# Dilation-16 attention group rewritten on 64×64 class blocks: packed scores, transposes, value products, mask, and the reload of the softmax statistics

A Trainium2 kernel in Tile, reviewed for correctness before it was run.

## The reference

~~~python
import jax, jax.numpy as jnp
from jax import lax
import numpy as np
D_MODEL = 1024
BATCH = 1
SEQ = 1024
DEPTH = 2
N_MIXERS = 2
N_ATTN_LAYERS = (DEPTH + 1) // 2
N_HGRN_LAYERS = DEPTH // 2
ATTN_HEAD_DIM = 64
ATTN_HEADS = D_MODEL // ATTN_HEAD_DIM
DILATED_PATTERNS = ((128, 1), (512, 4), (2048, 16))
N_GROUPS = len(DILATED_PATTERNS)
ROPE_THETA = 10000.0
HGRN_EXPAND = 128
HGRN_HEADS = D_MODEL // HGRN_EXPAND
HGRN_DK = HGRN_EXPAND
HGRN_DV = D_MODEL // HGRN_HEADS
HGRN_CHUNK = 64
D_FF = 4 * D_MODEL
LN_EPS = 1e-5
RMS_EPS = 1e-6
DEEPNORM_ALPHA = (2 * DEPTH) ** 0.25
DEEPNORM_BETA = (8 * DEPTH) ** -0.25
kernel_name = 'hybrid_dilated_attn_hgrn2_deepnorm'
F32 = jnp.float32
def layer_norm(x, g, b):
    xf = x.astype(F32)
    mu = jnp.mean(xf, axis=-1, keepdims=True)
    var = jnp.mean(jnp.square(xf - mu), axis=-1, keepdims=True)
    return ((xf - mu) * lax.rsqrt(var + LN_EPS) * g.astype(F32) + b.astype(F32)).astype(x.dtype)
def rotary(x, pos):
    e = x.shape[-1]
    half = e // 2
    inv = ROPE_THETA ** (-jnp.arange(half, dtype=F32) * (2.0 / e))
    ang = pos.astype(F32)[:, None] * inv[None, :]
    cos = jnp.cos(ang)[None, :, None, :]
    sin = jnp.sin(ang)[None, :, None, :]
    xf = x.astype(F32)
    x1, x2 = xf[..., :half], xf[..., half:]
    return jnp.concatenate([x1 * cos - x2 * sin, x2 * cos + x1 * sin], axis=-1).astype(x.dtype)
def dilated_window_attention(q, k, v, window, dilation):
    B, S, H, E = q.shape
    blk = window // dilation
    span = dilation * blk
    s_pad = -(-S // span) * span
    n = s_pad // dilation
    nb = n // blk
    pad = ((0, 0), (0, s_pad - S), (0, 0), (0, 0))
    def to_blocks(t):
        t = jnp.pad(t, pad).reshape(B, n, dilation, H, E).transpose(0, 2, 1, 3, 4)
        return t.reshape(B * dilation, nb, blk, H, E)
    def with_prev(t):
        prev = jnp.pad(t, ((0, 0), (1, 0), (0, 0), (0, 0), (0, 0)))[:, :-1]
        return jnp.concatenate([prev, t], axis=2)
    qb, kb, vb = to_blocks(q), to_blocks(k), to_blocks(v)
    kk, vv = with_prev(kb), with_prev(vb)
    s = jnp.einsum('znqhe,znkhe->znhqk', qb, kk).astype(F32) * (E ** -0.5)
    qi = jnp.arange(blk)[:, None]
    kj = jnp.arange(2 * blk)[None, :]
    dist = qi + blk - kj
    in_band = (dist >= 0) & (dist <= blk)
    kabs = jnp.arange(nb)[:, None, None] * blk + kj[None] - blk
    valid = in_band[None] & (kabs >= 0)
    s = jnp.where(valid[None, :, None], s, -jnp.inf)
    m = jnp.max(s, axis=-1, keepdims=True)
    p = jnp.exp(s - m)
    l = jnp.sum(p, axis=-1, keepdims=True)
    o = jnp.einsum('znhqk,znkhe->znqhe', (p / l).astype(v.dtype), vv)
    lse = (m + jnp.log(l))[..., 0].transpose(0, 1, 3, 2)
    def from_blocks(t):
        t = t.reshape(B, dilation, n, *t.shape[3:]).swapaxes(1, 2)
        return t.reshape(B, s_pad, *t.shape[3:])[:, :S]
    return from_blocks(o), from_blocks(lse)
def dilated_attention_mixer(x, w_in, w_out):
    B, S, _ = x.shape
    proj = (x @ w_in).reshape(B, S, N_GROUPS, 3, ATTN_HEADS, ATTN_HEAD_DIM)
    pos = jnp.arange(S)
    outs, lses = [], []
    for g, (window, dilation) in enumerate(DILATED_PATTERNS):
        q = rotary(proj[:, :, g, 0], pos)
        k = rotary(proj[:, :, g, 1], pos)
        o, lse = dilated_window_attention(q, k, proj[:, :, g, 2], window, dilation)
        outs.append(o)
        lses.append(lse)
    wts = jax.nn.softmax(jnp.stack(lses, axis=0), axis=0)
    o = jnp.einsum('gbsh,gbshe->bshe', wts, jnp.stack(outs, axis=0).astype(F32))
    return o.reshape(B, S, ATTN_HEADS * ATTN_HEAD_DIM).astype(x.dtype) @ w_out
def forget_lower_bounds(lb_logits):
    c = jnp.cumsum(jax.nn.softmax(lb_logits.astype(F32), axis=0), axis=0)
    return c - c[0]
def hgrn2_mixer(x, w_in, w_out, norm_g, lb):
    B, S, _ = x.shape
    H, K, V, C = HGRN_HEADS, HGRN_DK, HGRN_DV, HGRN_CHUNK
    nc = S // C
    q_raw, f_raw, i_raw = jnp.split(x @ w_in, [H * K, 2 * H * K], axis=-1)
    z = f_raw.astype(F32)
    log_f = jnp.logaddexp(jnp.log(lb), jnp.log1p(-lb) + jax.nn.log_sigmoid(z))
    key = (1.0 - lb) * jax.nn.sigmoid(-z)
    q = jax.nn.silu(q_raw.astype(F32))
    v = i_raw.astype(F32)
    def chunks(t, d):
        return t.reshape(B, nc, C, H, d).transpose(0, 3, 1, 2, 4)
    q, key, log_f, v = chunks(q, K), chunks(key, K), chunks(log_f, K), chunks(v, V)
    b = jnp.cumsum(log_f, axis=3)
    q_dec = q * jnp.exp(b)
    k_dec = key * jnp.exp(-b)
    causal = jnp.tril(jnp.ones((C, C), dtype=bool))
    a = jnp.where(causal, jnp.einsum('bhcid,bhcjd->bhcij', q_dec, k_dec), 0.0)
    o_intra = jnp.einsum('bhcij,bhcje->bhcie', a, v)
    b_last = b[:, :, :, -1:, :]
    kv = jnp.einsum('bhcjd,bhcje->bhcde', key * jnp.exp(b_last - b), v)
    chunk_decay = jnp.exp(b_last[:, :, :, 0, :])
    def step(state, inp):
        dec, kv_c = inp
        return dec[..., None] * state + kv_c, state
    s0 = jnp.zeros((B, H, K, V), F32)
    _, states = lax.scan(step, s0, (jnp.moveaxis(chunk_decay, 2, 0), jnp.moveaxis(kv, 2, 0)))
    o_inter = jnp.einsum('bhcid,cbhde->bhcie', q_dec, states)
    o = (o_intra + o_inter).transpose(0, 2, 3, 1, 4).reshape(B, S, H, V)
    o = o * lax.rsqrt(jnp.mean(o * o, axis=-1, keepdims=True) + RMS_EPS) * norm_g.astype(F32).reshape(H, V)
    return o.reshape(B, S, H * V).astype(x.dtype) @ w_out
def squared_relu_mlp(x, w_up, w_down):
    return jnp.square(jax.nn.relu(x @ w_up)) @ w_down
def setup_inputs(seed: int = 0) -> dict:
    key = jax.random.key(seed)
    ks = jax.random.split(key, 13)
    d_attn_in = N_GROUPS * 3 * ATTN_HEADS * ATTN_HEAD_DIM
    d_attn_out = ATTN_HEADS * ATTN_HEAD_DIM
    d_hgrn_in = 2 * HGRN_HEADS * HGRN_DK + HGRN_HEADS * HGRN_DV
    d_hgrn_out = HGRN_HEADS * HGRN_DV
    nrm = lambda k, shape, scale: jax.random.normal(k, shape, F32) * scale
    return {
        'x': nrm(ks[0], (BATCH, SEQ, D_MODEL), 1.0),
        'attn_w_in': nrm(ks[1], (N_ATTN_LAYERS, D_MODEL, d_attn_in), D_MODEL ** -0.5),
        'attn_w_out': nrm(ks[2], (N_ATTN_LAYERS, d_attn_out, D_MODEL), d_attn_out ** -0.5 * DEEPNORM_BETA),
        'hgrn_w_in': nrm(ks[3], (N_HGRN_LAYERS, D_MODEL, d_hgrn_in), D_MODEL ** -0.5),
        'hgrn_w_out': nrm(ks[4], (N_HGRN_LAYERS, d_hgrn_out, D_MODEL), d_hgrn_out ** -0.5 * DEEPNORM_BETA),
        'hgrn_norm_g': 1.0 + nrm(ks[5], (N_HGRN_LAYERS, d_hgrn_out), 0.02),
        'lb_logits': nrm(ks[6], (DEPTH, HGRN_HEADS * HGRN_DK), 0.1),
        'ln_mix_g': 1.0 + nrm(ks[7], (DEPTH, D_MODEL), 0.02),
        'ln_mix_b': nrm(ks[8], (DEPTH, D_MODEL), 0.02),
        'ln_ffn_g': 1.0 + nrm(ks[9], (DEPTH, D_MODEL), 0.02),
        'ln_ffn_b': nrm(ks[10], (DEPTH, D_MODEL), 0.02),
        'ffn_w_up': nrm(ks[11], (DEPTH, D_MODEL, D_FF), D_MODEL ** -0.5),
        'ffn_w_down': nrm(ks[12], (DEPTH, D_FF, D_MODEL), D_FF ** -0.5 * DEEPNORM_BETA),
    }
def reference(x, attn_w_in, attn_w_out, hgrn_w_in, hgrn_w_out, hgrn_norm_g, lb_logits,
              ln_mix_g, ln_mix_b, ln_ffn_g, ln_ffn_b, ffn_w_up, ffn_w_down):
    lbs = forget_lower_bounds(lb_logits)
    for i in range(DEPTH):
        j = i // N_MIXERS
        if i % N_MIXERS == 0:
            y = dilated_attention_mixer(x, attn_w_in[j], attn_w_out[j])
        else:
            y = hgrn2_mixer(x, hgrn_w_in[j], hgrn_w_out[j], hgrn_norm_g[j], lbs[i])
        x = layer_norm(DEEPNORM_ALPHA * x + y, ln_mix_g[i], ln_mix_b[i])
        y = squared_relu_mlp(x, ffn_w_up[i], ffn_w_down[i])
        x = layer_norm(DEEPNORM_ALPHA * x + y, ln_ffn_g[i], ln_ffn_b[i])
    return x
_drawn_inputs = setup_inputs
def setup_inputs(seed=0):
    import zlib
    import numpy as np
    out = dict(_drawn_inputs(seed))
    spreads = {}
    factors = {'hgrn_norm_g': 60.239, 'lb_logits': 8.0}
    for name, (base, spread) in spreads.items():
        noise = np.random.default_rng([zlib.crc32(name.encode()), seed]).standard_normal(out[name].shape)
        drawn = base * np.exp(spread * noise) if base else spread * noise
        out[name] = __import__('jax').numpy.asarray(drawn.astype(out[name].dtype))
    for name, factor in factors.items():
        out[name] = (out[name] * factor).astype(out[name].dtype)
    return out
~~~

## The kernel before

This version passed the check below.

Parts that the change does not touch are left out, as marked.

~~~python
import math
from contextlib import ExitStack
import concourse.bass as bass
import concourse.tile as tile
from concourse import mybir
from concourse.masks import make_identity
from concourse._compat import with_exitstack
F32 = mybir.dt.float32
F32R = mybir.dt.float32r
U8 = mybir.dt.uint8
AF = mybir.ActivationFunctionType
ALU = mybir.AluOpType
AX = mybir.AxisListType
P = 128
D = 1024
S = 1024
NK = D // P
HD = 64
NPAIR = 8
DIL = (1, 4, 16)
GORD = (2, 1, 0)
NG = 3
FF = 4096
NFF = FF // P
ALPHA = 4 ** 0.25
LN_EPS = 1e-5
RMS_EPS = 1e-6
CH = 64
NCH = S // CH
NSLOT = 49
NPRE = 2
PREA = 3
SPILL = (6, 5)
NKA = (6, 7)
EARLY = (2, 0)
FIRSTW = {0: ((0, 3), (1, 3)), 1: ((0, 4), (1, 4)), 2: ((0, 5), (2, 0), (1, 5), (3, 0), (4, 0), (2, 1), (5, 0)),
          3: ((3, 1), (4, 1), (0, 6), (5, 1), (1, 6)), 4: ((0, 7),), 5: ((1, 7), (0, 8), (0, 9), (1, 8)),
          6: ((1, 9), (0, 10), (0, 11))}
NWARM = 24
NSUM = (0, 1, 2, 3, 5)
FIRSTO = (30, 34)
NAHEAD = 8
NSTAY = 4
LATE = ({1: 5, 4: 6, 8: 4, 11: 7}, {1: 4, 4: 5, 8: 6, 11: 7})
LOADUP = 6
SPLITUP = 3
HOLD = 5
LOADDN = 8
SPLITDN = 2
FIRSTDN = 3
SPLIT3 = 4
SHIFT = 4
LOADW = 8
SPLITW = 5
UNIT0 = 3
KEEP = {9: 2, 11: 3, 13: 4, 15: 5, 18: 6}
RESIDENT = 2
MIX = ((20, 21, 21, 24, 25, 28, 28, 30, 30, 32, 32, 34, 34, 35),
       (30, 31, 33, 34, 35, 38, 38, 40, 40, 42, 42, 44, 44, 45))
STATS = ((12, 13, 15), (22, 23, 25))
ROPES = ((-5, -3, -3, -1, 1, 2), (5, 7, 7, 9, 11, 11))
ROPES0 = ((-5, -2, -1, 2), (-4, 0, 1, 4))
OFFS = ((1, 3, 5, 7, 9, 11), (11, 13, 15, 17, 19, 22))
# ... lines 64 to 88 left out
):
    nc = tc.nc
    cp = ctx.enter_context(tc.tile_pool(name="cp", bufs=1))
    up = ctx.enter_context(tc.tile_pool(name="up", bufs=NSLOT))
    wp = ctx.enter_context(tc.tile_pool(name="wp", bufs=3))
    sp = ctx.enter_context(tc.tile_pool(name="sp", bufs=4))
    ps = ctx.enter_context(tc.tile_pool(name="ps", bufs=1, space=bass.MemoryType.PSUM))
    dp = ctx.enter_context(tc.tile_pool(name="dp", bufs=1, space=bass.MemoryType.DRAM))
    def U(name, dt=F32):
        return up.tile([P, 1024], dt, name=name, tag="u")
    def bank(tag, name):
        return ps.tile([P, 512], F32, name=name, tag=tag, bufs={"mm": 3, "s": 2, "pt": 2, "o": 1}[tag])
    def small(shape, name, bufs=4, dt=F32):
        return sp.tile(shape, dt, name=name, tag=name, bufs=bufs)
    act = nc.scalar.activation
    class in_order:
# ... lines 105 to 108 left out
        def __exit__(self, *_):
            before = {}
            for i in list(nc.cur_bb.bb.instructions)[self.first:]:
                if i.engine in self.engines:
                    if i.engine in before:
                        tc.add_manual_dep(i, before[i.engine], mybir.DependencyInfo(
# ... lines 115 to 118 left out
    def behind(i, names):
        for name in names:
            tc.add_manual_dep(i, name, mybir.DependencyInfo(
# ... lines 122 to 124 left out
    ident = cp.tile([P, P], F32, name="ident")
# ... lines 126 to 129 left out
    eps_ln = cp.tile([P, 1], F32, name="eps_ln")
    nc.gpsimd.memset(eps_ln, LN_EPS)
    eps_rms = cp.tile([P, 1], F32, name="eps_rms")
    nc.gpsimd.memset(eps_rms, RMS_EPS)
    one = cp.tile([P, 1], F32, name="one")
# ... lines 135 to 146 left out
    class XT:
        def __init__(self, name):
            self.hi = [U(name + "h", F32R) for _ in range(NK // 2)]
            self.lo = [U(name + "l", F32R) for _ in range(NK // 2)]
        def h(self, k, c=slice(0, 512)):
            return self.hi[k // 2][:, (k % 2) * 512 + c.start:(k % 2) * 512 + c.stop]
        def l(self, k, c=slice(0, 512)):
            return self.lo[k // 2][:, (k % 2) * 512 + c.start:(k % 2) * 512 + c.stop]
    def new_xT(half, name):
# ... lines 156 to 178 left out
    def ln_math(z, gB, bB, store=None, sums=False):
        mv = small([P, 2], "lnmv")
        if sums:
# ... lines 182 to 184 left out
            for i in range(2):
                junk = wp.tile([P, 512], F32, name="lnsq", tag="pts", bufs=4)
# ... lines 187 to 225 left out
    def ln_tr(t, z, xs):
        x_ = xs[t // 4]
        c = slice((t % 4) * P, (t % 4) * P + P)
        for j, pt in enumerate(z_tr(z)):
            put(x_.hi[2 * j:2 * j + 2], x_.lo[2 * j:2 * j + 2], pt, c)
    class Fast:
        def __init__(self, name):
# ... lines 233 to 246 left out
        def add(self, t, z):
            half, c = t // 4, slice((t % 4) * P, (t % 4) * P + P)
            first = not self.seen or self.seen[0] == half
            self.seen.append(half)
            v, g = nc.vector, nc.gpsimd
            p0, p1 = z_tr(z)
            def scratch(n):
                return wp.tile([P, 512], F32, name=f"fs{n}", tag="p" if n % 2 else "pts", bufs=3 if n % 2 else 4)
# ... lines 255 to 259 left out
            else:
                put_("22", p1)
            if first:
                a, b = ("11", "21") if half == 0 else ("12", "22")
                act(self.keep(a, t), p0, AF.Copy)
                act(self.keep(b, t), p1, AF.Copy)
                return
            t1, t2, t3, t4 = (scratch(n) for n in (1, 2, 3, 4))
            if half == 1:
                w12 = scratch(0)
                act(w12, p0, AF.Copy)
                g.tensor_sub(t1, w12, self.keep("11", t))
                v.tensor_sub(t3, p1, w12)
# ... lines 273 to 295 left out
    def attention(pre, hc):
# ... lines 297 to 304 left out
        ORDA = (2, 1, 6, 7, 4, 5, 3)
        seq = [(gi, i, j) for gi in range(len(groups)) for i in ORDA for j in range(3)]
        L, R = slice(0, 512), slice(512, 1024)
        xtd = dp.tile([7, 2, P, 2048], F32, name="xtd")
        opT, xr, xc = {}, {}, {}
        def load_x(b, q, cs=(slice(0, 1024),)):
            half, k0 = int(b[1]) - 1, (int(b[0]) - 1) * 2048 + q * 1024
            xr.setdefault(b, []).append(U("x" + b))
# ... lines 313 to 330 left out
        def third_c(q):
            hi, lo = opT.setdefault(2, ([], []))
            hi.append(U("xh", F32R))
            lo.append(U("xl", F32R))
            act(hi[q], xc["T2"][q], AF.Copy)
        def third_d(q):
            hi, lo = opT[2]
            nc.vector.tensor_sub(lo[q], xc["T2"][q], hi[q].bitcast(F32))
        def make_T(i, between=None):
            combine_T(i)
            src = {1: "11", 2: "21", 6: "T2", 7: "T3", 3: "22", 5: "T1", 4: "T4"}[i]
            src = xc.pop(src) if src == "T3" or src == "T4" else xc[src] if src in xc else xr[src]
            hi = [U("xh", F32R) for _ in range(2)]
            lo = [U("xl", F32R) for _ in range(2)]
# ... lines 345 to 387 left out
        def split_w_(n):
            if n >= len(seq):
                return
            gi, i, j = seq[n]
            v = nc.vector
            a = [raw[gi, j, half][:, c] if (gi, j, half) in raw else None for half in (0, 1) for c in (L, R)]
            if i == 6:
                t = U("wc")
                s1, s2 = comb[gi, j] = t[:, L], t[:, R]
                v.tensor_add(s1, a[2], a[3])
                v.tensor_sub(s2, s1, a[0])
            elif i == 7:
                v.tensor_sub(a[2], a[0], a[2])
            elif i == 4:
                s2 = comb[gi, j][1]
                v.tensor_sub(s2, raw[gi, j, 0][:, R], s2)
            src = a[{2: 1, 1: 0, 7: 2, 4: 3}[i]] if i in (2, 1, 7, 4) else comb[gi, j][0 if i == 5 else 1]
            t = H[n] = U("H", F32R)
            act(t[:, L], src, AF.Copy)
            lows[n] = src
        lows = {}
        def low_w(n):
            if n in lows:
                v = nc.vector
                v.tensor_sub(H[n][:, R], lows.pop(n), H[n][:, L].bitcast(F32))
        mask = cp.tile([P, 384], F32, name="mask")
        sel = cp.tile([P, NG * P], F32R, name="bsel")
        frow = U("frow", F32R)
        mdram = dp.tile([NPAIR, NG, 2, 2, S], F32, name="mdram")
        allS = cp.tile([P, P + 16], F32, name="stats")
        nc.gpsimd.memset(allS, 0.0)
        def constants():
            nc.sync.dma_start(cosT, cos_t)
            nc.sync.dma_start(sinT, sin_t)
            nc.sync.dma_start(mask, masks)
        def constants2():
            selw = wp.tile([P, 512], F32, name="selw", tag="p")[:, :NG * P]
            nc.sync.dma_start(selw, bsel)
            act(sel, selw, AF.Copy)
            nc.gpsimd.memset(frow.bitcast(F32), 0.0)
        def cls(tl, g):
            d = DIL[g]
            return tl if d == 1 else tl.rearrange("p (r n) -> p n r", r=d)
        def nat(ap, g):
            d = DIL[g]
            return ap if d == 1 else ap.rearrange("p (n r) -> p n r", r=d)
        def rope(e, g, nm):
            rot = U("rot")
            for b4 in range(4):
                o = (b4 ^ 1) * 32
                nc.sync.dma_start(rot[b4 * 32:b4 * 32 + 32, :], e[o:o + 32, :])
            qT = U(nm)
            nc.vector.tensor_mul(cls(qT, g), nat(e, g), nat(cosT, g))
            return qT, (lambda: nc.vector.tensor_mul(rot, rot, sinT),
                        lambda: nc.vector.tensor_add(cls(qT, g), cls(qT, g), nat(rot, g)))
        def pieces(pr, g, qT, kT, vT, og, sS, tail):
            st = {}
            def has_prev(b):
                return (g == 0 and b > 0) or (g == 1 and b % 2 == 1)
            def vtrans():
                vn = U("vn")
                for j in range(2):
                    pt = bank("pt", "vpt")
                    for i in range(4):
                        b = j * 4 + i
                        nc.tensor.transpose(pt[:, i * P:(i + 1) * P], vT[:, b * P:(b + 1) * P], ident)
                    act(vn[:, j * 512:(j + 1) * 512], pt, AF.Copy)
                st["vn"] = vn
            def qk(*tiles):
                sb = [bank("s", "s") for _ in range(2)]
                at, c0 = {}, 0
                for b in sum(tiles, ()):
                    prev = has_prev(b)
                    n = 256 if prev else 128
                    k0 = (b - 1 if prev else b) * P
                    at[b] = slice(c0, c0 + n)
                    c0 += n
                    for h in range(2):
                        nc.tensor.matmul(sb[h][:, at[b]], qT[h * HD:(h + 1) * HD, b * P:(b + 1) * P],
                                         kT[h * HD:(h + 1) * HD, k0:k0 + n], start=True, stop=True,
                                         skip_group_check=True)
                for tile_ in tiles:
                    whole = wp.tile([P, 512], F32, name="p", tag="p")
                    st["p", tile_] = whole
                    for i, b in enumerate(tile_):
                        prev = has_prev(b)
                        n = 256 if prev else 128
                        m = mask[:, 0:256] if prev else (mask[:, 256:384] if g == 2 else mask[:, 128:256])
                        p = [whole[:, (2 * i + h) * n:(2 * i + h + 1) * n] for h in range(2)]
                        for h in range(2):
                            nm = sS[:, 0, h, b:b + 1]
                            nc.vector.tensor_tensor_reduce(p[h], sb[h][:, at[b]], m, -0.125, 3.0e38,
                                                           op0=ALU.add, op1=ALU.min, accum_out=nm)
                        for h in range(2):
                            act(p[h], p[h], AF.Exp, bias=sS[:, 0, h, b:b + 1], scale=-1.0,
                                accum_out=sS[:, 1, h, b:b + 1])
            def ptr(tile_):
                pt = bank("pt", "ppt")
                pts = wp.tile([P, 512], F32, name="pts", tag="pts", bufs=4)
                p = st.pop(("p", tile_))
                n = len(tile_) * 2 * (2 if has_prev(tile_[0]) else 1)
                for i in range(n):
                    nc.tensor.transpose(pt[:, i * P:(i + 1) * P], p[:, i * P:(i + 1) * P], ident)
                for i, b in enumerate(tile_):
                    st["pt", b] = pts[:, i * 256:]
                act(pts[:, :n * P], pt[:, :n * P], AF.Copy)
            def pv(b):
                if b % 4 == 0:
                    st["o"] = bank("o", "o")
                o = st["o"]
                pts = st.pop(("pt", b))
                nb = 2 if has_prev(b) else 1
                for i in range(nb):
                    kb = b - nb + 1 + i
                    for h in range(2):
                        nc.tensor.matmul(o[h * HD:(h + 1) * HD, (b % 4) * P:(b % 4 + 1) * P],
                                         st["vn"][:, kb * P + h * HD:kb * P + (h + 1) * HD],
                                         pts[:, (h * nb + i) * P:(h * nb + i + 1) * P],
                                         start=i == 0, stop=i == nb - 1, skip_group_check=True)
                if b % 4 == 3:
                    hb = b // 4
                    d = DIL[g]
                    if d == 1:
                        act(og[:, hb * 512:(hb + 1) * 512], o, AF.Copy)
                    else:
                        r = d // 2
                        act(og.rearrange("p (n r) -> p r n", r=d)[:, hb * r:(hb + 1) * r, :],
                            o.rearrange("p (r n) -> p r n", r=r), AF.Copy)
            def qks(*tiles):
                return [lambda: qk(*tiles)]
            def run(f, bs):
                return [lambda b=b: f(b) for b in bs]
            one = [(b,) for b in range(8)]
            if tail:
                return [
                    qks(*one[0:2]) + [vtrans],
                    qks(*one[2:4]) + run(ptr, one[0:2]),
                    run(pv, (0, 1)) + qks(*one[4:6]) + run(ptr, one[2:4]),
                    run(pv, (2, 3)) + qks(*one[6:8]) + run(ptr, one[4:6]),
                    run(pv, (4, 5)) + run(ptr, one[6:8]),
                    run(pv, (6, 7)),
                ]
            first, second = run(pv, range(4)), run(pv, range(4, 8))
            if g == 2:
                two = [(b, b + 1) for b in range(0, 8, 2)]
                return [qks(*two[0:2]) + [vtrans], qks(*two[2:4]) + run(ptr, two[0:2]), [],
                        first + run(ptr, two[2:4]), [], second]
            if g == 1:
                return [qks((0, 2), (4, 6)) + [vtrans], qks((1,), (3,)) + run(ptr, ((0, 2), (4, 6))),
                        qks((5,), (7,)) + run(ptr, ((1,), (3,))), first + run(ptr, ((5,), (7,))), [], second]
            return [qks(*one[0:2]) + [vtrans], qks(*one[2:4]) + run(ptr, one[0:2]),
                    qks(*one[4:6]) + run(ptr, one[2:4]), first + qks(*one[6:8]) + run(ptr, one[4:6]),
                    run(ptr, one[6:8]), second]
        def combine_tr(pr, g, slot, ml, tail):
            pt = bank("pt" if tail else "o", "mpt")
            q0 = slot * 32
            if DIL[g] == 1:
                for w in range(2):
                    nc.tensor.transpose(pt[:, w * P:w * P + P], allS[:, 16 * w:16 * w + P], ident)
                act(ml[:, :, 0, :], pt[0:16, 0:2 * P].rearrange("p (w t) -> p w t", w=2), AF.Copy)
                return
            nc.tensor.transpose(pt[:, 0:P], allS[:, 0:P], ident)
            sr = small([P, P], "sr", 2)
            act(sr[q0:q0 + 32], pt[q0:q0 + 32, 0:P], AF.Copy)
            yield
            md = mdram[pr, g]
            d = DIL[g]
            nc.scalar.dma_start(md.rearrange("w h (b q) -> (w h b) q", q=P), sr[q0:q0 + 32])
            yield
            for w in range(2):
                for h in range(2):
                    nc.sync.dma_start(
                        ml[8 * h:8 * h + 8, w, g, :].rearrange("i (r n) -> i r n", r=d),
                        md[w, h].rearrange("(r i n) -> i r n", r=d, i=8))
            yield
        def combine(pr, ml):
            def cv(tl, g):
                d = DIL[g]
                return tl if d == 1 else tl.rearrange("p (r n) -> p n r", r=d)
            m = ml[:, 0]
            l = ml[:, 1]
            v = nc.vector
            mn = small([16, P], "mn", 1)
            v.tensor_tensor(nat(mn, 1), nat(m[:, 0], 1), cv(m[:, 1], 1), op=ALU.min)
            v.tensor_tensor(nat(mn, 2), nat(mn, 2), cv(m[:, 2], 2), op=ALU.min)
            for g in range(NG):
                v.tensor_sub(cv(m[:, g], g), nat(mn, g), cv(m[:, g], g))
            act(m, m, AF.Exp)
            yield
            v.tensor_mul(l, l, m)
            den = mn
            v.tensor_add(nat(den, 1), nat(l[:, 0], 1), cv(l[:, 1], 1))
            v.tensor_add(nat(den, 2), nat(den, 2), cv(l[:, 2], 2))
            yield
            v.reciprocal(den, den)
            for g in range(NG):
                v.tensor_mul(nat(l[:, g], g), cv(m[:, g], g), nat(den, g))
            fh = wp.tile([P, 512], F32R, name="fh", tag="p")[:16, :NG * P].rearrange("p (g t) -> p g t", t=P)
            fl = wp.tile([P, 512], F32R, name="fl", tag="pts", bufs=4)[:16, :NG * P].rearrange("p (g t) -> p g t", t=P)
# ... lines 587 to 597 left out
            yield
        def combine_mul(pr, og, hb):
            c = slice(hb * 512, hb * 512 + 512)
            acc = og[0]
            for g in GORD:
                fb = bank("pt", "fb")
                nc.tensor.matmul(fb, sel[:, g * P:(g + 1) * P], frow[:, c], start=True, stop=True)
                if pr == NPAIR - 1 and hb == 0 and g != GORD[-1]:
                    ahead_of["begin"].append(latest().name)
                nc.vector.tensor_mul(og[g][:, c], og[g][:, c], fb)
                yield
            nc.vector.tensor_add(og[2][:, c], og[2][:, c], og[1][:, c])
            nc.vector.tensor_add(acc[:, c], acc[:, c], og[2][:, c])
            yield
            if hb:
# ... lines 613 to 622 left out
        ep, acc, part = {}, {}, {}
        ml, ogs = {}, {}
        def half_of(tile, h, d):
            if d == 1:
# ... lines 627 to 629 left out
        def product(n):
            gi, i, j = seq[n]
            begin, end = i in (2, 1, 5), i in (2, 4, 3)
            if begin:
                acc[j] = bank("mm", "pmm")
            o, w = acc[j], H.pop(n)
            hi, lo = opT[n // 3]
            for k in range(4):
                wh, wl = w[:, k * P:(k + 1) * P], w[:, 512 + k * P:512 + (k + 1) * P]
                c = slice(k % 2 * 512, k % 2 * 512 + 512)
                nc.tensor.matmul(o, wh, hi[k // 2][:, c], start=begin and k == 0, stop=False, skip_group_check=True)
                nc.tensor.matmul(o, wh, lo[k // 2][:, c], start=False, stop=False, skip_group_check=True)
                nc.tensor.matmul(o, wl, hi[k // 2][:, c], start=False, stop=end and k == 3, skip_group_check=True)
            v = nc.vector
            if i == 2:
# ... lines 645 to 661 left out
            if i == 2:
                act(p2, ox, AF.Copy)
            elif i == 1:
                v.tensor_add(c11, ox, p2)
            elif i == 6:
                act(u2, ox, AF.Copy)
            elif i == 7:
                act(u3, oy, AF.Copy)
            elif i == 4:
                act(half_of(ey, 0, dy), oy, AF.Copy)
            elif i == 5:
                v.tensor_add(half_of(ey, 1, dy), oy, u3)
# ... lines 674 to 677 left out
        def unit_work(gi, a, base):
            pr, g = groups[gi][a]
            if pr not in ml:
                ml[pr] = small([16, 2, NG, P], "ml", 1)
                ogs[pr] = [None] * NG
            u = 2 * gi + a
            slot = 0 if DIL[g] == 1 else 1 + (u // 3 * 2 + u % 3) % 3
            sS = allS[:, slot * 32:slot * 32 + 32].rearrange("p (w a b) -> p w a b", w=2, a=2)
            adds = {}
            def rope_of(t):
                res[a, t], adds[t] = rope(ep.pop((gi, a, 0 if t == 1 else 1)), g, "qT" if t == 0 else "kT")
            def begin():
                ogs[pr][g] = U("og")
                p = pieces(pr, g, res.pop((a, 0)), res.pop((a, 1)), ep.pop((gi, 2, a)), ogs[pr][g], sS, last)
                for f in p[0]:
                    f()
                work.extend(p[1:])
            work = []
            later = [lambda: [f() for f in work.pop(0)] for _ in range(5)]
            last = gi == len(groups) - 1
            trs = combine_tr(pr, g, slot, ml[pr], last)
            stats = [lambda: next(trs, None)] * 3
            mix = []
            if g == GORD[-1]:
                steps = combine(pr, ml[pr])
                mix = [lambda: next(steps, None)] * 5
                for hb in range(2):
# ... lines 705 to 850 left out
    def outproj_ln(pr, oN, fill, resid, gB_ap, bB_ap, keep, weights):
# ... lines 852 to 908 left out
        ahead = [k for k in range(NK)]
        def second(n):
            for _ in range(n):
                if ahead and len(oN) > ahead[0]:
# ... lines 913 to 1022 left out
    def ffn(li, res, gB_ap, bB_ap, last, pre=None):
        hd = hds[li]
        SRC = ("A11", "A12", "S4", "A22", "S1", "S2", "S3")
        NB = ("11", "21", "22", "T4", "T1", "T2", "T3")
        NP = NFF // 2
        v, g = nc.vector, nc.gpsimd
        L, R = slice(0, 512), slice(512, 1024)
# ... lines 1030 to 1049 left out
        def split_up(n):
# ... lines 1051 to 1062 left out
            if i in (6, 7):
                c1 = wp.tile([P, 512], F32, name="wc1", tag="p")
                c2 = wp.tile([P, 512], F32, name="wc2", tag="pts", bufs=4)
# ... lines 1066 to 1153 left out
        ORD = (1, 6, 7, 5, 4, 2)
        PASS = ((0, 1), (2,), (3,))
# ... lines 1156 to 1194 left out
        def split_down(n):
# ... lines 1196 to 1201 left out
            if n - HOLD in begun:
                for i in list(nc.cur_bb.bb.instructions)[first:]:
                    tc.add_manual_dep(i, begun[n - HOLD], mybir.DependencyInfo(
                        mybir.DependencyClass.NoSync, mybir.DependencyReason.DATA), reason="hold")
        def split_step(n):
            i, j, qs = steps[n]
            t, r = rows_.pop(n)
            if i == 3:
                S_ = wp.tile([P, 512], F32R, name="d3s", tag="pts", bufs=4)
# ... lines 1211 to 1218 left out
            S_ = parts_of(t, "dS")
# ... lines 1220 to 1392 left out
    def hgrn_consts():
        lg = cp.tile([P, 2, 8], F32, name="lg")
        nc.sync.dma_start(lg, lb_logits)
        cc = {}
        def c8(name):
            cc[name] = cp.tile([P, 8], F32, name="hc_" + name)
# ... lines 1399 to 1402 left out
        e = cp.tile([P, 2, 8], F32, name="hc_e")
# ... lines 1404 to 1427 left out
        A = safe_ln(lb, "A")
        cut(A, lb, "Am")
        C = safe_ln(oml, "C")
# ... lines 1431 to 1441 left out
        CA = c8("CA")
        v.tensor_sub(CA, C, A)
        g = cp.tile([P, 8], F32, name="hg")
        nc.sync.dma_start(g, hgrn_g)
        cm = cp.tile([P, 512], U8, name="cm")
        cmf = wp.tile([P, 512], F32, name="cmf", tag="p")
# ... lines 1448 to 1462 left out
    def hgrn(xs, late, consts, pre, gw):
# ... lines 1464 to 1470 left out
        def head_pieces(hd, kd, kd2, qd, vT, dec, oNt):
# ... lines 1472 to 1481 left out
            def amat(j):
                s = bank("s", "as")
                for i in range(4):
                    t = j * 4 + i
                    nc.tensor.matmul(s[:, i * P:(i + 1) * P], kd[:, t * P:(t + 1) * P], qd[:, t * P:(t + 1) * P],
                                     start=True, stop=True, skip_group_check=True)
                nc.vector.copy_predicated(aTs[j], cm, s)
            def kv(j):
                if j == 0:
                    st["S"] = [U("stA"), U("stB")]
                kb = [bank("s" if j else "pt", "kvps") for _ in range(2)]
                cs = [c for c in range(j * 8, j * 8 + 8) if c < NCH - 1]
                for c in cs:
                    r = slice((c % 2) * CH, (c % 2) * CH + CH)
                    t = c // 2
                    nc.tensor.matmul(kb[c % 2][:, (t % 4) * P:(t % 4 + 1) * P], st["k2n"][r, t * P:(t + 1) * P],
                                     st["vn"][r, t * P:(t + 1) * P], start=True, stop=True, skip_group_check=True)
                for c in cs:
                    dst = state(c + 1)
# ... lines 1501 to 1503 left out
                    else:
                        nc.vector.scalar_tensor_tensor(dst, state(c), dec[:, c:c + 1], kvc,
                                                       op0=ALU.mult, op1=ALU.add)
            def state(c):
                return st["S"][c // 8][:, (c % 8) * P:(c % 8 + 1) * P]
            def omat(j):
                o = bank("o" if j == 0 else "s", "ho")
                for i in range(4):
                    t = j * 4 + i
                    cs = slice(i * P, (i + 1) * P)
                    both = [(c, o[(c % 2) * CH:(c % 2) * CH + CH, cs]) for c in (2 * t, 2 * t + 1)]
                    for c, oc in both:
                        nc.tensor.matmul(oc, aTs[j][:, i * P + (c % 2) * CH:i * P + (c % 2) * CH + CH],
                                         st["vn"][:, t * P:(t + 1) * P], start=True, stop=c == 0,
                                         skip_group_check=True)
                    for c, oc in both:
                        if c:
                            nc.tensor.matmul(oc, qd[:, c * CH:(c + 1) * CH], state(c), start=False, stop=True,
                                             skip_group_check=True)
                sq = wp.tile([P, 512], F32, name="sq", tag="p")
                act(sq, o, AF.Square)
                w = small([P, 4, 4], "rms")
                nc.vector.tensor_reduce(w[:, 0], sq.rearrange("p (t e) -> p t e", e=P), axis=AX.X, op=ALU.add)
                nc.vector.tensor_scalar(w[:, 0], w[:, 0], 1.0 / P, RMS_EPS, op0=ALU.mult, op1=ALU.add)
                act(w[:, 1], w[:, 0], AF.Ln)
                act(w[:, 1], w[:, 1], AF.Exp, scale=-0.5)
                nc.vector.tensor_mul(w[:, 2], w[:, 0], w[:, 1])
                nc.vector.tensor_mul(w[:, 2], w[:, 2], w[:, 1])
                nc.vector.tensor_scalar(w[:, 2], w[:, 2], -0.5, 1.5, op0=ALU.mult, op1=ALU.add)
                nc.vector.tensor_mul(w[:, 3], w[:, 2], w[:, 1])
                on = wp.tile([P, 512], F32, name="on", tag="pts", bufs=4)
                nc.vector.tensor_mul(on.rearrange("p (t e) -> p t e", e=P), o.rearrange("p (t e) -> p t e", e=P),
                                     w[:, 3].unsqueeze(2).broadcast_to([P, 4, P]))
                st["on", j] = on
            def otr(j):
                on = st.pop(("on", j))
                pt = bank("o" if j else "pt", "opt")
                for i in range(4):
                    nc.tensor.transpose(pt[:, i * P:(i + 1) * P], on[:, i * P:(i + 1) * P], ident)
                act(oNt[:, j * 512:(j + 1) * 512], pt, AF.Identity, scale=gT[:, hd:hd + 1])
                if hd < SPILL[1] and j == 1:
                    nc.sync.dma_start(ond[1, hd], oNt)
            amats = [lambda: amat(0), lambda: amat(1)]
            keys = lambda: trans(kd2, "k2n")
            return [
                [lambda: trans(vT, "vn")] + (amats + [keys] if hd else [keys] + amats),
                [lambda: kv(0)],
                [lambda: omat(0), lambda: kv(1)],
# ... lines 1552 to 1556 left out
        def gate(hd, t, e, cur, c):
            n = c.stop - c.start
            cv = slice(c.start // CH, c.stop // CH)
            if t == 1:
                if "a" not in cur:
                    cur.update(a=U("a1"), kd=U("ls"), kd2=e[1], dec=small([P, NCH], "dec", 2))
                z, a1, ls, dec = cur["kd2"][:, c], cur["a"][:, c], cur["kd"][:, c], cur["dec"][:, cv]
                act(a1, z, AF.Abs)
                act(a1, a1, AF.Exp, scale=-1.0)
                act(a1, a1, AF.Ln, bias=one)
                nc.vector.scalar_tensor_tensor(ls, z, 0.0, a1, op0=ALU.min, op1=ALU.subtract)
                nc.vector.scalar_tensor_tensor(z, z, 0.0, a1, op0=ALU.max, op1=ALU.add)
                act(a1, ls, AF.Abs, bias=CA[:, hd:hd + 1])
                act(a1, a1, AF.Exp, scale=-1.0)
                act(a1, a1, AF.Ln, bias=one)
                nc.vector.tensor_scalar(ls, ls, C[:, hd:hd + 1], A[:, hd:hd + 1], op0=ALU.add, op1=ALU.max)
                nc.vector.tensor_add(ls, ls, a1)
                nc.vector.tensor_tensor_scan(a1, sm[:, c], ls, 0.0, op0=ALU.mult, op1=ALU.add)
                bl = a1.rearrange("p (c i) -> p c i", i=CH)[:, :, CH - 1:CH]
                nc.gpsimd.tensor_add(z, z, a1)
                act(ls, z, AF.Exp, bias=C[:, hd:hd + 1], scale=-1.0)
                zv = z.rearrange("p (c i) -> p c i", i=CH)
                nc.vector.tensor_tensor(zv, bl.broadcast_to([P, n // CH, CH]), zv, op=ALU.subtract)
                act(z, z, AF.Exp, bias=C[:, hd:hd + 1])
                act(dec, bl.rearrange("p c i -> p (c i)"), AF.Exp)
            elif t == 0:
                if "qd" not in cur:
                    cur.update(qd=e[0], a3=U("a3"))
                q, a3 = cur["qd"][:, c], cur["a3"][:, c]
                act(a3, q, AF.Abs)
                act(a3, a3, AF.Exp, scale=-1.0)
                act(a3, a3, AF.Ln, bias=one)
                nc.vector.scalar_tensor_tensor(a3, q, 0.0, a3, op0=ALU.min, op1=ALU.subtract)
                nc.gpsimd.tensor_add(a3, a3, cur["a"][:, c])
                act(a3, a3, AF.Exp)
                nc.vector.tensor_mul(q, q, a3)
        oN = []
# ... lines 1594 to 1596 left out
        for hd in range(8):
# ... lines 1598 to 1605 left out
            for t, h in slots:
# ... lines 1607 to 1613 left out
                o = proj(loaded[bi], xs[h])
                act(e[t][:, h * 512:(h + 1) * 512], o, AF.Copy)
                both = (t, 1 - h) in seen
                seen.add((t, h))
                if pend:
                    for f in pend.pop(0):
                        f()
                if late:
                    late.pop(0)()
                if hd == 0 or both:
                    gate(hd, t, e, cur, slice(h * 512, h * 512 + 512) if hd == 0 else slice(0, S))
            for i in range(3):
                del loaded[hd * 3 + i]
# ... lines 1627 to 1639 left out
    ond = dp.tile([2, NK, P, S], F32, name="ond")
    hds = [dp.tile([7, NFF // 2, P, 512], F32, name=f"hd{i}") for i in range(2)]
    p1d = dp.tile([2, NAHEAD, P, 512], F32, name="p1d")
    x1d = dp.tile([S, D], F32, name="x1d")
    x3d = dp.tile([S, D], F32, name="x3d")
    x5d = dp.tile([S, D], F32, name="x5d")
# ... lines 1646 to 1650 left out
    xf, late = outproj_ln(pr, oN, fill, lambda t: x[t * P:(t + 1) * P, :],
                          ln_mix_g[0], ln_mix_b[0], x1d, lambda: next(f))
    hc = hc[0]
    xs, late = rest(f, xf, late)
    pr = Out(w_hgrn_out, "h", 1)
    oN, fill = hgrn(xs, late, hc, pr.pre, gw)
    f = ffn(1, x5d, ln_ffn_g[1], ln_ffn_b[1], True)
    xf, late = outproj_ln(pr, oN, fill, lambda t: x3d[t * P:(t + 1) * P, :],
                          ln_mix_g[1], ln_mix_b[1], x5d, lambda: next(f))
    rest(f, xf, late)
def _constants():
    import numpy as np
    f = np.float32
    half = HD // 2
    inv = (f(10000.0) ** (-np.arange(half, dtype=f) * f(2.0 / HD))).astype(f)
    ang = inv[:, None] * np.arange(S, dtype=f)[None, :]
    c, s = np.cos(ang).astype(f), np.sin(ang).astype(f)
    cos_t = np.concatenate([c, c, c, c], 0)
    sin_t = np.concatenate([-s, s, -s, s], 0)
    qi = np.arange(P)[:, None]
    kj = np.arange(P)[None, :]
    neg = f(-1.0e30)
    prev = np.where(kj >= qi, f(0), neg)
    own = np.where(kj <= qi, f(0), neg)
    pk = np.where((kj <= qi) & (kj // 64 == qi // 64), f(0), neg)
    masks = np.concatenate([prev, own, pk], 1).astype(f)
    cm = ((kj >= qi) & (kj // CH == qi // CH)).astype(f)
    cmask = np.tile(cm, (1, 4))
    sm = np.ones((P, S), f)
    sm[:, ::CH] = 0.0
    rows = np.arange(P)[:, None]
    bsel = np.concatenate([((rows // 4 == g) & (rows % 2 == np.arange(P)[None, :] // HD)).astype(f)
                           for g in range(NG)], 1)
    return {"cos_t": cos_t, "sin_t": sin_t, "masks": masks, "cmask": cmask, "smask": sm, "bsel": bsel}
def _arrays(inputs):
    import numpy as np
    i = {k: np.asarray(v) for k, v in inputs.items()}
    def cols(w):
        n = w.shape[-1] // P
        return w.reshape(NK, P, n, P).transpose(2, 1, 0, 3).reshape(n, P, NK * P)
    x = i["x"][0]
    xt = x.T.reshape(NK, P, 2, 512).transpose(2, 1, 0, 3).reshape(2, P, NK * 512)
    arr = {
        "x": x,
        "xT": xt,
        "w_attn": cols(i["attn_w_in"][0]),
        "w_attn_out": i["attn_w_out"][0].reshape(NK, P, D),
        "w_hgrn": cols(i["hgrn_w_in"][0]),
        "w_hgrn_out": i["hgrn_w_out"][0].reshape(NK, P, D),
# ... lines 1700 to 1704 left out
        "ln_ffn_b": i["ln_ffn_b"],
        "w_up": np.stack([cols(i["ffn_w_up"][l]) for l in range(2)]),
        "w_down": i["ffn_w_down"].reshape(2, NFF, P, D),
    }
    arr.update(_constants())
    return {k: np.ascontiguousarray(v) for k, v in arr.items()}
def kernel(**inputs):
    import numpy as np
    import concourse.bacc as _bacc
    import concourse.tile as _tile
# ... lines 1715 to 1718 left out
    args = [nc.dram_tensor(k, v.shape, _mybir.dt.from_np(v.dtype), kind="ExternalInput").ap()
            for k, v in arrays.items()]
    o = nc.dram_tensor("out_0_dram", (S, D), F32, kind="ExternalOutput").ap()
# ... lines 1722 to 1726 left out
~~~

## The change

With dilation 16 and 1024 positions, every residue class holds 64 tokens, so a 128-wide block is two independent 64×64 causal problems and half of each masked 128×128 score tile is wasted. The change computes only the diagonal 64×64 blocks and puts the two heads on the two partition halves, swapped for odd classes so that all four 64×64 corners of the PE array are used. Mask-add, exponential and transposes then work on half the data. The statistics come out by class and half instead of by head, and the DRAM reload in `combine_tr` undoes that order.

~~~diff
--- before.py
+++ after.py
@@ -409,9 +409,9 @@
         def low_w(n):
             if n in lows:
                 v = nc.vector
                 v.tensor_sub(H[n][:, R], lows.pop(n), H[n][:, L].bitcast(F32))
-        mask = cp.tile([P, 384], F32, name="mask")
+        mask = cp.tile([P, 320], F32, name="mask")
         sel = cp.tile([P, NG * P], F32R, name="bsel")
         frow = U("frow", F32R)
         mdram = dp.tile([NPAIR, NG, 2, 2, S], F32, name="mdram")
         allS = cp.tile([P, P + 16], F32, name="stats")
@@ -471,17 +471,57 @@
                     st["p", tile_] = whole
                     for i, b in enumerate(tile_):
                         prev = has_prev(b)
                         n = 256 if prev else 128
-                        m = mask[:, 0:256] if prev else (mask[:, 256:384] if g == 2 else mask[:, 128:256])
+                        m = mask[:, 0:256] if prev else mask[:, 128:256]
                         p = [whole[:, (2 * i + h) * n:(2 * i + h + 1) * n] for h in range(2)]
                         for h in range(2):
                             nm = sS[:, 0, h, b:b + 1]
                             nc.vector.tensor_tensor_reduce(p[h], sb[h][:, at[b]], m, -0.125, 3.0e38,
                                                            op0=ALU.add, op1=ALU.min, accum_out=nm)
                         for h in range(2):
                             act(p[h], p[h], AF.Exp, bias=sS[:, 0, h, b:b + 1], scale=-1.0,
                                 accum_out=sS[:, 1, h, b:b + 1])
+            def qk16(j):
+                sb = bank("s", "s")
+                whole = wp.tile([P, 512], F32, name="p", tag="p")
+                blocks = [(b, cl, slice((b % 4 * 2 + cl) * 64, (b % 4 * 2 + cl) * 64 + 64))
+                          for b in range(4 * j, 4 * j + 4) for cl in range(2)]
+                for b, cl, c in blocks:
+                    q = slice(b * P + cl * 64, b * P + cl * 64 + 64)
+                    for h in range(2):
+                        r = slice(h * HD, (h + 1) * HD)
+                        nc.tensor.matmul(sb[(h ^ cl) * HD:(h ^ cl) * HD + HD, c], qT[r, q], kT[r, q],
+                                         start=True, stop=True, skip_group_check=True)
+                for b, cl, c in blocks:
+                    nc.vector.tensor_tensor_reduce(whole[:, c], sb[:, c], mask[:, 256:320], -0.125, 3.0e38,
+                                                   op0=ALU.add, op1=ALU.min, accum_out=sS[:, 0, cl, b:b + 1])
+                for b, cl, c in blocks:
+                    act(whole[:, c], whole[:, c], AF.Exp, bias=sS[:, 0, cl, b:b + 1], scale=-1.0,
+                        accum_out=sS[:, 1, cl, b:b + 1])
+                st["p", j] = whole
+            def ptr16(j):
+                pt = bank("pt", "ppt")
+                pts = wp.tile([P, 512], F32, name="pts", tag="pts", bufs=4)
+                p = st.pop(("p", j))
+                for i in range(4):
+                    nc.tensor.transpose(pt[:, i * P:(i + 1) * P], p[:, i * P:(i + 1) * P], ident)
+                act(pts, pt, AF.Copy)
+                st["pt", j] = pts
+            def pv16(j):
+                o = bank("o", "o")
+                pts = st.pop(("pt", j))
+                for i in range(4):
+                    b = 4 * j + i
+                    for h in range(2):
+                        for cl in range(2):
+                            r = slice(cl * 64, cl * 64 + 64)
+                            c = slice(i * P + cl * 64, i * P + cl * 64 + 64)
+                            m = i * P + (h ^ cl) * 64
+                            nc.tensor.matmul(o[h * HD:(h + 1) * HD, c], st["vn"][r, b * P + h * HD:b * P + (h + 1) * HD],
+                                             pts[r, m:m + 64], start=True, stop=True, skip_group_check=True)
+                act(og.rearrange("p (n r) -> p r n", r=16)[:, j * 8:(j + 1) * 8, :],
+                    o.rearrange("p (r n) -> p r n", r=8), AF.Copy)
             def ptr(tile_):
                 pt = bank("pt", "ppt")
                 pts = wp.tile([P, 512], F32, name="pts", tag="pts", bufs=4)
                 p = st.pop(("p", tile_))
@@ -528,11 +568,10 @@
                     run(pv, (6, 7)),
                 ]
             first, second = run(pv, range(4)), run(pv, range(4, 8))
             if g == 2:
-                two = [(b, b + 1) for b in range(0, 8, 2)]
-                return [qks(*two[0:2]) + [vtrans], qks(*two[2:4]) + run(ptr, two[0:2]), [],
-                        first + run(ptr, two[2:4]), [], second]
+                return [run(qk16, (0,)) + [vtrans], run(qk16, (1,)) + run(ptr16, (0,)), [],
+                        run(pv16, (0,)) + run(ptr16, (1,)), [], run(pv16, (1,))]
             if g == 1:
                 return [qks((0, 2), (4, 6)) + [vtrans], qks((1,), (3,)) + run(ptr, ((0, 2), (4, 6))),
                         qks((5,), (7,)) + run(ptr, ((1,), (3,))), first + run(ptr, ((5,), (7,))), [], second]
             return [qks(*one[0:2]) + [vtrans], qks(*one[2:4]) + run(ptr, one[0:2]),
@@ -555,11 +594,15 @@
             nc.scalar.dma_start(md.rearrange("w h (b q) -> (w h b) q", q=P), sr[q0:q0 + 32])
             yield
             for w in range(2):
                 for h in range(2):
-                    nc.sync.dma_start(
-                        ml[8 * h:8 * h + 8, w, g, :].rearrange("i (r n) -> i r n", r=d),
-                        md[w, h].rearrange("(r i n) -> i r n", r=d, i=8))
+                    to = ml[8 * h:8 * h + 8, w, g, :].rearrange("i (r n) -> i r n", r=d)
+                    if g == 2:
+                        for cl in range(2):
+                            nc.sync.dma_start(to.rearrange("i (b x) n -> i x b n", x=2)[:, cl],
+                                              md[w, cl].rearrange("(b x i n) -> x i b n", x=2, i=8, n=8)[h ^ cl])
+                        continue
+                    nc.sync.dma_start(to, md[w, h].rearrange("(r i n) -> i r n", r=d, i=8))
             yield
         def combine(pr, ml):
             def cv(tl, g):
                 d = DIL[g]
@@ -1671,9 +1714,9 @@
     kj = np.arange(P)[None, :]
     neg = f(-1.0e30)
     prev = np.where(kj >= qi, f(0), neg)
     own = np.where(kj <= qi, f(0), neg)
-    pk = np.where((kj <= qi) & (kj // 64 == qi // 64), f(0), neg)
+    pk = np.where(kj[:, :64] <= qi % 64, f(0), neg)
     masks = np.concatenate([prev, own, pk], 1).astype(f)
     cm = ((kj >= qi) & (kj // CH == qi // CH)).astype(f)
     cmask = np.tile(cm, (1, 4))
     sm = np.ones((P, S), f)
~~~

## The check

The check is the build for the chip, then a run in the instruction-level simulator with its race detector on. The run must end, and the outputs must be finite and agree with the reference within bounds. The ways it can end:

A. it passes
B. a data race: two accesses to the same memory (SBUF, PSUM or DRAM) that nothing orders, a PSUM bank conflict among them
C. a semaphore race: a wait that different increments can meet, or an increment or clear that is not ordered with a wait and can change what the wait sees
D. deadlock or hang: instructions wait on each other for ever, whether the build finds the cycle, the simulator stops, or the run times out
E. NaN or inf turns up in an output or on the way
F. wrong values: finite, but they differ from the reference by more than the check allows
G. a read of memory that was never written or still holds another tile's data, or an access out of bounds
H. the build refuses the kernel: no space, an operand or instruction that the hardware rules do not allow, or a check of the builder such as low-precision accumulation
I. the chip stops the program with an error

## The review, before the run

**PSUM writes from two row tiles (least trusted).** In `qk16` the operands sit on rows `h*HD` and the result goes to `sb[(h ^ cl) * HD:...]`. One half of one bank is therefore written from row tile 0 and row tile 1 in turn: (0→0), (1→1), (0→1), (1→0). `pv16` does the same, with `vn[r]` on rows `cl*64` and output on half `h`. The older code kept row tiles in separate banks (`sb[h]`, `kb[c % 2]`). The Trainium skill's PSUM page says that two TensorE writes from different row tiles into one bank and quadrant can collide on silicon. The check here is a simulator run. These matmuls share one in-order queue and write disjoint columns, so a detector looking for unordered accesses has little to flag. The risk is real but not decisive.

**Written bits.** Every new matmul has `start=True, stop=True`, and nothing accumulates. A start clears bits, not data. The older `qk` and `pv` also packed many starts into one bank.

**Matmul shapes.** In `qk16`, K=M=N=64, and both operands use the same `r`. In `pv16`, `vn[r]` and `pts[r]` share rows `cl*64`. Outputs start at partition 0 or 64. Row halves and column halves were each used before; only the 64×64 combination is new.

**Score layout.** Columns `(b%4*2+cl)*64` cover 8×64 = 512, so `whole` is fully written before `ptr16` reads it. Partition is `(h^cl)*64+q`. The transpose gives rows `cl*64+k` and columns `i*128+(h^cl)*64+q`, which is the `m` in `pv16`. The output column `i*128+cl*64` is local class 2i+cl. With b=4j+i this is global class 8j+2i+cl, matching `[:, j*8:(j+1)*8, :]`.

**Mask.** `kj[:, :64] <= qi % 64` broadcasts to [128,64]. The concatenation is 128+128+64 = 320 columns, matching the new tile and DMA. Removing the g==2 branch from `qk` would hurt only if the tail ran group 2. The slot formula implies units in GORD order, so the last two units, 22 and 23, are groups 1 and 0.

**Statistics.** `sS[:, w, cl, b]` holds all 32 columns, each written on 128 partitions. After the transpose, DRAM row (w, cl, b) has column (h^cl, q). The load splits `md[w, cl]` as `(b x i n)` with sizes 8·2·8·8 = 1024 and picks `[h ^ cl]`, giving [i,b,n] = [8,8,8]. The destination `(b x)` of 16 at index `cl` is class 2b+cl, also [8,8,8]. Element (i,n) is position 8i+n on both sides, as before. The `continue` skips only the old load, and the `yield` is still reached.

**Ordering.** The sixteen score matmuls precede all DVE reads of that bank, and Tile supplies the semaphores. The paired reload DMAs interleave in `ml` but touch disjoint elements. Their DRAM source is a tracked tile written by the earlier scalar-queue DMA.

**Slots.** `qk16` takes one `s` bank per call where `qk` took two. It holds at most two `p` tiles (bufs=3), and the old path asked for four. There is one `pts` tile per half (bufs=4). `o` is allocated twice per unit, as before. The piece list still has six entries against `p[0]` plus five `later` steps. No new wait cycle appears.

**Numerics.** Dropped entries had exponential 0 and never won the minimum, so the max, sum and product are mathematically unchanged. The diagonal is always allowed, so each sum is at least one term.

**Residual doubts.** These are the builder's handling of 64×64 fp32 tiles and any simulator check on row tiles sharing a bank. Hidden code that reads `mdram` or `allS` in the old order would also break, but none is visible.

Chances: A 0.67, B 0.14, C 0.01, D 0.03, E 0.01, F 0.06, G 0.02, H 0.05, I 0.01.

Forecast: A.

## The result

The version failed with a data race.

~~~text
PsumBankConflict: PSUM bank conflict (core 0): PE WRITE(s_776) and the earlier PE WRITE(s_776) both use PSUM bank 1, partitions 64-95, and nothing orders them: the earlier instruction is PE instruction #338 and engine PE is only synchronized with PE instructions through #300. PSUM collision: two Tensor Engine matmuls from different row tiles (stationary operands at SBUF partitions 64 and 0, tiling mode 64x64) write the same PSUM bank quadrant (partitions 64-127 and 64-127) without ordering. The PE array runs different row tiles of one tiling mode concurrently; on trn2 this is NRT error 1004 (PSUM_COLLISION) at 4 or more fp32 columns per matmul and silently wrong sums at 1-2 columns. Order the two with a semaphore wait, or put them on different banks. (neuron-cc's scheduler fences such pairs, in a pass concourse does not run; Tile serializes the accesses to each PSUM bank.)
Prior Instruction I-779 :  PE Matmult out=[dt.float32@s_776_set+32768:[[512, 64], [1, 64]]] in=[dt.float32@kT_659_set+65536:[[1024, 64], [1, 64]], dt.float32@qT_577_set+65536:[[1024, 64], [1, 64]]] start_tensor_calc=True stop_tensor_calc=True tile_size=(64, 64) tile_position=(64, 64) 
Current Instruction I-780 :  PE Matmult out=[dt.float32@s_776_set+32832:[[512, 64], [1, 64]]] in=[dt.float32@kT_659_set+64:[[1024, 64], [1, 64]], dt.float32@qT_577_set+64:[[1024, 64], [1, 64]]] start_tensor_calc=True stop_tensor_calc=True tile_size=(64, 64) tile_position=(0, 64) 
~~~

## The repair

A later version passed the same check. Against the failing version:

~~~diff
--- before.py
+++ after.py
@@ -476,57 +476,58 @@
                         p = [whole[:, (2 * i + h) * n:(2 * i + h + 1) * n] for h in range(2)]
                         for h in range(2):
                             nm = sS[:, 0, h, b:b + 1]
                             nc.vector.tensor_tensor_reduce(p[h], sb[h][:, at[b]], m, -0.125, 3.0e38,
                                                            op0=ALU.add, op1=ALU.min, accum_out=nm)
                         for h in range(2):
                             act(p[h], p[h], AF.Exp, bias=sS[:, 0, h, b:b + 1], scale=-1.0,
                                 accum_out=sS[:, 1, h, b:b + 1])
             def qk16(j):
-                sb = bank("s", "s")
+                sb = [bank("s", "s") for _ in range(2)]
                 whole = wp.tile([P, 512], F32, name="p", tag="p")
                 blocks = [(b, cl, slice((b % 4 * 2 + cl) * 64, (b % 4 * 2 + cl) * 64 + 64))
                           for b in range(4 * j, 4 * j + 4) for cl in range(2)]
                 for b, cl, c in blocks:
                     q = slice(b * P + cl * 64, b * P + cl * 64 + 64)
                     for h in range(2):
                         r = slice(h * HD, (h + 1) * HD)
-                        nc.tensor.matmul(sb[(h ^ cl) * HD:(h ^ cl) * HD + HD, c], qT[r, q], kT[r, q],
-                                         start=True, stop=True, skip_group_check=True)
+                        nc.tensor.matmul(sb[cl][(h ^ cl) * HD:(h ^ cl) * HD + HD, b % 4 * 64:b % 4 * 64 + 64],
+                                         qT[r, q], kT[r, q], start=True, stop=True, skip_group_check=True)
                 for b, cl, c in blocks:
-                    nc.vector.tensor_tensor_reduce(whole[:, c], sb[:, c], mask[:, 256:320], -0.125, 3.0e38,
-                                                   op0=ALU.add, op1=ALU.min, accum_out=sS[:, 0, cl, b:b + 1])
+                    nc.vector.tensor_tensor_reduce(whole[:, c], sb[cl][:, b % 4 * 64:b % 4 * 64 + 64],
+                                                   mask[:, 256:320], -0.125, 3.0e38, op0=ALU.add, op1=ALU.min,
+                                                   accum_out=sS[:, 0, cl, b:b + 1])
                 for b, cl, c in blocks:
                     act(whole[:, c], whole[:, c], AF.Exp, bias=sS[:, 0, cl, b:b + 1], scale=-1.0,
                         accum_out=sS[:, 1, cl, b:b + 1])
                 st["p", j] = whole
             def ptr16(j):
                 pt = bank("pt", "ppt")
                 pts = wp.tile([P, 512], F32, name="pts", tag="pts", bufs=4)
                 p = st.pop(("p", j))
                 for i in range(4):
                     nc.tensor.transpose(pt[:, i * P:(i + 1) * P], p[:, i * P:(i + 1) * P], ident)
                 act(pts, pt, AF.Copy)
                 st["pt", j] = pts
-            def pv16(j):
-                o = bank("o", "o")
-                pts = st.pop(("pt", j))
-                for i in range(4):
-                    b = 4 * j + i
-                    for h in range(2):
-                        for cl in range(2):
-                            r = slice(cl * 64, cl * 64 + 64)
-                            c = slice(i * P + cl * 64, i * P + cl * 64 + 64)
-                            m = i * P + (h ^ cl) * 64
-                            nc.tensor.matmul(o[h * HD:(h + 1) * HD, c], st["vn"][r, b * P + h * HD:b * P + (h + 1) * HD],
-                                             pts[r, m:m + 64], start=True, stop=True, skip_group_check=True)
-                act(og.rearrange("p (n r) -> p r n", r=16)[:, j * 8:(j + 1) * 8, :],
-                    o.rearrange("p (r n) -> p r n", r=8), AF.Copy)
+            def pv16():
+                o = [bank(tag, "o") for tag in ("o", "pt")]
+                for b in range(8):
+                    pts = st["pt", b // 4]
+                    for cl in range(2):
+                        r = slice(cl * 64, cl * 64 + 64)
+                        for h in range(2):
+                            m = b % 4 * P + (h ^ cl) * 64
+                            nc.tensor.matmul(o[cl][h * HD:(h + 1) * HD, b * 64:b * 64 + 64],
+                                             st["vn"][r, b * P + h * HD:b * P + (h + 1) * HD], pts[r, m:m + 64],
+                                             start=True, stop=True, skip_group_check=True)
+                for cl in range(2):
+                    act(og.rearrange("p (n b x) -> p x b n", b=8, x=2)[:, cl],
+                        o[cl].rearrange("p (b n) -> p b n", b=8), AF.Copy)
             def ptr(tile_):
                 pt = bank("pt", "ppt")
                 pts = wp.tile([P, 512], F32, name="pts", tag="pts", bufs=4)
                 p = st.pop(("p", tile_))
                 n = len(tile_) * 2 * (2 if has_prev(tile_[0]) else 1)
                 for i in range(n):
                     nc.tensor.transpose(pt[:, i * P:(i + 1) * P], p[:, i * P:(i + 1) * P], ident)
                 for i, b in enumerate(tile_):
                     st["pt", b] = pts[:, i * 256:]
@@ -563,20 +564,20 @@
                     qks(*one[0:2]) + [vtrans],
                     qks(*one[2:4]) + run(ptr, one[0:2]),
                     run(pv, (0, 1)) + qks(*one[4:6]) + run(ptr, one[2:4]),
                     run(pv, (2, 3)) + qks(*one[6:8]) + run(ptr, one[4:6]),
                     run(pv, (4, 5)) + run(ptr, one[6:8]),
                     run(pv, (6, 7)),
                 ]
             first, second = run(pv, range(4)), run(pv, range(4, 8))
             if g == 2:
-                return [run(qk16, (0,)) + [vtrans], run(qk16, (1,)) + run(ptr16, (0,)), [],
-                        run(pv16, (0,)) + run(ptr16, (1,)), [], run(pv16, (1,))]
+                return [run(qk16, (0,)) + [vtrans], run(qk16, (1,)) + run(ptr16, (0,)), run(ptr16, (1,)),
+                        [pv16], [], []]
             if g == 1:
                 return [qks((0, 2), (4, 6)) + [vtrans], qks((1,), (3,)) + run(ptr, ((0, 2), (4, 6))),
                         qks((5,), (7,)) + run(ptr, ((1,), (3,))), first + run(ptr, ((5,), (7,))), [], second]
             return [qks(*one[0:2]) + [vtrans], qks(*one[2:4]) + run(ptr, one[0:2]),
                     qks(*one[4:6]) + run(ptr, one[2:4]), first + qks(*one[6:8]) + run(ptr, one[4:6]),
                     run(ptr, one[6:8]), second]
         def combine_tr(pr, g, slot, ml, tail):
             pt = bank("pt" if tail else "o", "mpt")
             q0 = slot * 32
~~~

## Which parts matter

Each of these was run through the same check:

- only the part of the repair at lines 493 to 497 (from `nc.tensor.matmul(sb[(h ^ cl) * HD:(h ^ cl) * HD + HD, c], qT[r, q], kT`) of the failing version: was refused by the build ("IndexError: too many indices for AP: access pattern is 1-dimensional, but 2 were indexed /   line 801, in attention: f() /   line 737, in begin: f()")
- the repair without its part at lines 485 to 485 (from `sb = bank("s", "s")`) of the failing version: was refused by the build ("IndexError: too many indices for AP: access pattern is 1-dimensional, but 2 were indexed /   line 801, in attention: f() /   line 737, in begin: f()")

## Why

The fault is in `qk16`. Every score block of a call goes into one bank, `sb = bank("s", "s")`, through `nc.tensor.matmul(sb[(h ^ cl) * HD:(h ^ cl) * HD + HD, c], qT[r, q], kT[r, q],`. The operand rows come from `r = slice(h * HD, (h + 1) * HD)`, so `h` picks the row tile of the PE array. `h ^ cl` picks the output half, so each half receives both row tiles.

For one `b` the four matmuls run in this order:

- cl=0, h=0: operand rows 0–63, output partitions 0–63.
- cl=0, h=1: operand rows 64–127, output partitions 64–127.
- cl=1, h=0: operand rows 0–63, output partitions 64–127.
- cl=1, h=1: operand rows 64–127, output partitions 0–63.

The tool names the second and third of these. In the prior instruction the output offset is 32768 = 64·512, which is partition 64, column 0. Its `kT` offset is 65536 = 64·1024, which is partition 64, column 0. That is b=0, cl=0, h=1 in the call with j=0.

In the current instruction the output offset is 32832 = 64·512 + 64, which is partition 64, column 64. Its `kT` offset is 64, which is partition 0, column 64. That is b=0, cl=1, h=0. The printed tile positions, (64, 64) and (0, 64), agree.

The two are adjacent matmuls from different row tiles into the same quadrants of one bank. No wait lies between them, since PE is synchronized with its own instructions only through #300 and the prior one is #338. The checker counts row tiles as concurrent, so queue order does not order them. Disjoint columns do not help, because the checker's unit is bank and quadrant.

The repair allocates `sb = [bank("s", "s") for _ in range(2)]` and writes `sb[cl]`. In `sb[0]`, row tile h writes half h. In `sb[1]`, row tile h writes half 1−h. Each half of each bank now has a single row tile, so the conflicting pair no longer exists. The reported pair is removed, not merely hidden from the check. Both row tiles still write each `sb` bank, on different halves; the check accepts that, and no run on a chip is shown. The reduce must read `sb[cl]` with the new columns to match.

The failing `pv16` has the same pattern. Rows `r = slice(cl * 64, cl * 64 + 64)` for both values of `cl` write `o[h * HD:(h + 1) * HD, c]` in one bank. The repair gives each `cl` its own bank, one tagged "o" and one tagged "pt". Each of the two banks holds all eight `b` of one `cl`, so both `ptr16` calls must come before the merged function. That explains the merged function, the new evacuation pattern and the new piece list.

The mask, the 320-column tile and the statistics reload are untouched by the repair, which passed with them as they were.

The two partial runs do not isolate the cause. With `sb` still a single bank, `sb[cl]` takes a row of the access pattern, and the second index raises the IndexError. They show only that the allocation and its uses must change together.

No run repaired `qk16` alone, so it is not shown that `pv16` would also have been reported; the same rule says it would (not run). The evidence also does not settle why Tile put no wait between the two matmuls, although the message says that Tile serializes the accesses to each bank.

## On a chip

The fault is to be expected there too. The Trainium skill's page "PSUM — Partial Sum Buffer" reports that two TensorE writes from different row tiles of one tiling mode into one bank and quadrant raise error 1004 at four or more fp32 columns per matmul, and the tool message says the same. These matmuls write 64 columns each; the kernel itself was not run on a chip.

## The review in hindsight

The review named the cause, put it first, listed the exact order (0→0), (1→1), (0→1), (1→0), and found the same pattern in `pv16`. It still chose another letter, with 0.14 on B.

The step that went wrong is "These matmuls share one in-order queue and write disjoint columns, so a detector looking for unordered accesses has little to flag." It assumed that issue order keeps two row tiles apart and that disjoint columns matter. Neither was checked.

The rule it cited is about exactly such a pair: two TensorE writes, which always share one queue, and it is stated per bank and quadrant. Row tiles exist so that matmuls can overlap in the array, so an order of starts and ends does not exclude simultaneous writes.

The review had also noticed that the older code kept row tiles in separate banks (`sb[h]`, `kb[c % 2]`). The change dropped that separation, and no line restored an order.

It further treated "The check here is a simulator run" as a reason for safety, although the stated check has a race detector and the letter B includes PSUM bank conflicts.

Its mask and statistics checks are consistent with the repaired version, which kept the mask and the reload and passed. Its slot check is not borne out by that run, since the repair changed the bank allocation.

## What to carry to other kernels

When a change makes matmuls use part of the array rows, write down for each one its operand start partition, its output start partition and its bank. Two different operand row tiles of one tiling mode must not write the same bank and quadrant unless a wait or an explicit drain separates them; program order on the PE queue and disjoint columns are not enough. Here, giving each mapping of row tile to output half its own bank passed the check. The Trainium skill's PSUM page also quotes AWS that different row tiles cannot access one bank at the same time, without limiting this to a quadrant, so look as well at row tiles that share a bank on different halves. Where older code keeps row tiles in separate banks, treat that separation as a requirement before packing them together.
